# A change to a kernel

A Trainium2 kernel in raw Bass. Each change is traced through the code before it is run; then its result is given, and at the end why.

## The inputs

From the reference program:

~~~python
D_MODEL = 1024
BATCH = 1
SEQ = 2048
DEPTH = 1
D_MIX = D_MODEL
DN_WIDTH = D_MIX // 2
DN_HEADS = 4
DN_HEAD_DIM = DN_WIDTH // DN_HEADS
DN_CONV = 4
DN_CHUNK = 64
CF_WIDTH = D_MIX - DN_WIDTH
CF_KERNEL = 31
IN_COLS = 4 * DN_WIDTH + 2 * DN_HEADS + 2 * CF_WIDTH
N_GROUPS = 8
EXPERTS_PER_GROUP = 8
N_EXPERTS = N_GROUPS * EXPERTS_PER_GROUP
TOP_K = 2
D_EXPERT = D_MODEL // 2
MOE_BLOCK = 128
EPS = 1e-6
N_MOD = 6
kernel_name = "hybrid_deltanet_conformer_hmoe_block"
F32 = jnp.float32
_drawn_inputs = setup_inputs
def setup_inputs(seed: int = 0) -> dict:
    key = jax.random.key(seed)
    ks = jax.random.split(key, 32)
    L, D = DEPTH, D_MODEL
    nrm = lambda k, shape, s: jax.random.normal(k, shape, F32) * s
    gain = lambda k, shape: 1.0 + 0.02 * jax.random.normal(k, shape, F32)
    dt = jnp.exp(jax.random.uniform(ks[7], (L, DN_HEADS), F32) * (math.log(0.1) - math.log(1e-3)) + math.log(1e-3))
    return {
        "x": nrm(ks[0], (BATCH, SEQ, D), 1.0),
        "c": nrm(ks[1], (BATCH, D), 1.0),
        "w_ada": nrm(ks[2], (L, D, N_MOD * D), 0.5 * D ** -0.5),
        "b_ada": nrm(ks[3], (L, N_MOD * D), 0.02),
        "norm_pre_mix": gain(ks[4], (L, D)),
        "norm_post_mix": gain(ks[5], (L, D)),
        "w_in": nrm(ks[6], (L, D, IN_COLS), D ** -0.5),
        "dn_conv_w": nrm(ks[8], (L, DN_CONV, 3 * DN_WIDTH), DN_CONV ** -0.5),
        "dn_a_log": jnp.log(jax.random.uniform(ks[9], (L, DN_HEADS), F32, 1.0, 16.0)),
        "dn_dt_bias": dt + jnp.log(-jnp.expm1(-dt)),
        "dn_norm_w": gain(ks[10], (L, DN_HEAD_DIM)),
        "cf_pw1_b": nrm(ks[11], (L, 2 * CF_WIDTH), 0.02),
        "cf_dw_w": nrm(ks[12], (L, CF_KERNEL, CF_WIDTH), CF_KERNEL ** -0.5),
        "cf_dw_b": nrm(ks[13], (L, CF_WIDTH), 0.02),
        "cf_ln_w": gain(ks[14], (L, CF_WIDTH)),
        "cf_ln_b": nrm(ks[15], (L, CF_WIDTH), 0.02),
        "w_out": nrm(ks[16], (L, D_MIX, D), D_MIX ** -0.5),
        "norm_pre_ffn": gain(ks[17], (L, D)),
        "norm_post_ffn": gain(ks[18], (L, D)),
        "w_router_group": nrm(ks[19], (L, D, N_GROUPS), D ** -0.5),
        "b_router_group": nrm(ks[20], (L, N_GROUPS), 0.01),
        "w_router_expert": nrm(ks[21], (L, D, N_EXPERTS), D ** -0.5),
        "b_router_expert": nrm(ks[22], (L, N_EXPERTS), 0.01),
        "w_gate": nrm(ks[23], (L, N_EXPERTS, D, D_EXPERT), D ** -0.5),
        "w_up": nrm(ks[24], (L, N_EXPERTS, D, D_EXPERT), D ** -0.5),
        "w_down": nrm(ks[25], (L, N_EXPERTS, D_EXPERT, D), D_EXPERT ** -0.5),
    }
def setup_inputs(seed=0):
    import zlib
    import numpy as np
    out = dict(_drawn_inputs(seed))
    spreads = {}
    factors = {'cf_ln_b': 2.693, 'norm_post_ffn': 8.0, 'b_router_expert': 2.887}
    for name, (base, spread) in spreads.items():
        noise = np.random.default_rng([zlib.crc32(name.encode()), seed]).standard_normal(out[name].shape)
        drawn = base * np.exp(spread * noise) if base else spread * noise
        out[name] = __import__('jax').numpy.asarray(drawn.astype(out[name].dtype))
    for name, factor in factors.items():
        out[name] = (out[name] * factor).astype(out[name].dtype)
    return out
~~~

## The kernel

This version passes the check below. Parts that the changes do not touch are left out, as marked.

~~~python
from contextlib import ExitStack
import numpy as np
import concourse.bass as bass
from concourse import mybir
from concourse.alu_op_type import AluOpType as ALU
P = 128
SEQ, D = 2048, 1024
NCH = SEQ // P
KD = D // P
HEADS, HD = 4, 128
DNW = HEADS * HD
CFW = D - DNW
CFG = CFW // P
DNT, CFT = 4, 31
QKVG = 3 * DNW // P
COL_Z, COL_BA, COL_CFA, COL_CFB = 3 * DNW, 4 * DNW, 4 * DNW + 2 * HEADS, 4 * DNW + 2 * HEADS + CFW
IN_COLS = COL_CFB + CFW
LEVELS = 7
# ... lines 19 to 21 left out
DE = 512
KE = DE // P
# ... lines 24 to 38 left out
CH_DWB = CH_CFW + CFG * CFT
CH_LNW, CH_LNB = CH_DWB + CFG, CH_DWB + 2 * CFG
CH_COLS = CH_DWB + 3 * CFG
C_ID, C_UI, C_US, C_LS, C_ONE, C_LV = 0, 1, 2, 3, 4, 5
# ... lines 43 to 51 left out
def build_setup(nc, ctx, t, dram):
    with ExitStack() as own:
# ... lines 54 to 86 left out
        def _(act):
# ... lines 88 to 99 left out
            act.dma_start(t.wout[:], dram["w_out"]).then_inc(w_in_loaded, 16)
# ... lines 101 to 124 left out
        def _(dve):
# ... lines 126 to 141 left out
            dve.tensor_copy(t.B1[:], cols[:, 0, :])
# ... lines 143 to 150 left out
def build_mixer(nc, t, dram):
    sems = []
    with ExitStack() as own:
# ... lines 154 to 158 left out
        xin = sb("xin", [P, D])
        junk = sb("junk", [P, D], BF16)
        hT = sb("hT", [P, KD, P])
        pre = sb("pre", [P, QKVG, DNT - 1 + P])
        cfpre = sb("cfpre", [P, CFG, CFT - 1 + P])
        cv = sb("cv", [P, QKVG, P])
        cvf = sb("cvf", [P, CFG, P])
        glut = sb("glut", [P, CFG, P])
        zg = sb("zg", [P, HEADS, HD])
# ... lines 168 to 174 stand in the diff
        kw, bv = sb("kw", [P, HEADS, HD]), sb("bv", [P, HEADS, HD])
        EU, KT, attnT = sb("EU", [P, HEADS, P]), sb("KT", [P, HEADS, P]), sb("attnT", [P, HEADS, P])
        Kl = [sb("Kl0", [P, HEADS, P]), sb("Kl1", [P, HEADS, P])]
# ... lines 178 to 180 left out
        lnsq = sq[:, 0:CFG, :]
        lnr = sb("lnr", [P, P])
        (ss0, rs0, ss1, rs1, ss2, rs2, v0, v1, v2) = (small[:, n:n + 1] for n in range(9))
# ... lines 184 to 196 left out
        pj = [ps("pj0_ps", [P, 4, P]), ps("pj1_ps", [P, 4, P])]
        misc = ps("misc_ps", [P, 512])
        b5, b6, b7 = (ps(f"dn{n}_ps", [P, HEADS, P]) for n in range(3))
        wideT = wide[:].rearrange("p (k c) -> p k c", k=KD)
        m_ssq, m_gate, m_ba = misc[:, 0:8], misc[:, 8:20], misc[:, 24:32]
        m_mean, m_var, m_lg = misc[:, 128:256], misc[:, 256:384], misc[:, 384:384 + NR]
        (x_loaded, x_ss, x_var, x_rstd, xn_ready, xnT_ps, hT_ready) = map(sem, (
            "x_loaded", "x_ss", "x_var", "x_rstd", "xn_ready", "xnT_ps", "hT_ready"))
        (cfa_ps, cfb_ps, q_ps, k_ps, v_ps, z_ps, ba_ps) = map(sem, (
            "cfa_ps", "cfb_ps", "q_ps", "k_ps", "v_ps", "z_ps", "ba_ps"))
        (cfa_evac, cfb_evac, q_evac, k_evac, v_evac, z_evac) = map(sem, (
# ... lines 208 to 210 left out
        (ba_biased, ba_neg, ba_exp, ba_ln, beta_den, softplus, g_ready, gU_ready, dec_ps, gates_ps,
         dec_exp, gates_exp, EU_ready, nbe_ready) = map(sem, (
            "ba_biased", "ba_neg", "ba_exp", "ba_ln", "beta_den", "softplus", "g_ready", "gU_ready",
            "dec_ps", "gates_ps", "dec_exp", "gates_exp", "EU_ready", "nbe_ready"))
        (qkv_act, qk_sq, kv_ps, ssq_ps, ssn_ready, rqk_ready, khat_ready, bv_ready, kw_ready, kdec_ready,
         khatT_ps, khatT_ready, kk_ps, attn_ps, KT_ready, attnT_ready) = map(sem, (
# ... lines 217 to 221 left out
        (wT_ps, nwT_ready, oS_ps, vn_ps, vn_ready, oa_ps, dS_ps, S_decayed, S_ready, o_step, o_ss, o_rs,
         o_gated, oT_ps, oT_ready) = map(sem, (
            "wT_ps", "nwT_ready", "oS_ps", "vn_ps", "vn_ready", "oa_ps", "dS_ps", "S_decayed", "S_ready",
            "o_step", "o_ss", "o_rs", "o_gated", "oT_ps", "oT_ready"))
        (mean_ps, xc_ready, xc_sq, var_ps, lnr_var, lnr_ready, cfn_ready, cf_ready) = map(sem, (
            "mean_ps", "xc_ready", "xc_sq", "var_ps", "lnr_var", "lnr_ready", "cfn_ready", "cf_ready"))
        (xr_loaded, mix_ps, mix_ss, mix_var, mix_rstd, mix_normed, x1_ready, x1_ss, x1_var, x1_rstd,
         h2n_ready, x1_out, h2n_out, h2T_ps, h2T_ready, lg_ps, lg_ready, lg_out, pstep, consts_set) = map(sem, (
            "xr_loaded", "mix_ps", "mix_ss", "mix_var", "mix_rstd", "mix_normed", "x1_ready", "x1_ss",
            "x1_var", "x1_rstd", "h2n_ready", "x1_out", "h2n_out", "h2T_ps", "h2T_ready", "lg_ps",
            "lg_ready", "lg_out", "pool_step", "consts_set"))
        ident = t.cst[:, C_ID, :]
        xd = dram["x"].rearrange("(n p) d -> n p d", p=P)
        x1d = dram["x1"].rearrange("(n p) d -> n p d", p=P)
        h2d = dram["h2"].rearrange("(n p) d -> n p d", p=P)
        def chunk(ap, i):
            return ap[bass.ds(i, 1)].rearrange("o p d -> (o p) d")
        ITEMS = ((COL_CFA, 1, cfa_ps, v_evac, 0), (COL_CFB, 0, cfb_ps, z_evac, 0),
                 (0, 1, q_ps, cfa_evac, 1), (DNW, 0, k_ps, cfb_evac, 1), (2 * DNW, 1, v_ps, q_evac, 1))
        block = own.enter_context(nc.Block())
        @block.sync
        def _(sp):
            def load_x(j):
                sp.wait_ge(xnT_ps, j)
                sp.dma_start(xin[:], chunk(xd, j)).then_inc(x_loaded, 16)
            def load_xr(i):
                sp.wait_ge(x1_out, 16 * i)
                sp.wait_ge(x1_rstd, i)
                sp.wait_ge(h2n_ready, i)
                sp.dma_start(x1[:], chunk(xd, i)).then_inc(xr_loaded, 16)
            def stores(i):
# ... lines 253 to 255 left out
                sp.dma_start(chunk(h2d, i), h2n[:]).then_inc(h2n_out, 16)
                sp.wait_ge(lg_ready, i + 1)
                sp.dma_start(chunk(dram["lg"], i), lgs[:]).then_inc(lg_out, 16)
            load_x(0)
            load_x(1)
            with sp.Fori(0, NCH - 2) as i:
                load_xr(i)
                load_x(i + 2)
                stores(i)
            for i in (NCH - 2, NCH - 1):
                load_xr(i)
                stores(i)
            sp.wait_ge(x1_out, 16 * NCH)
            sp.wait_ge(h2n_out, 16 * NCH)
            sp.wait_ge(lg_out, 16 * NCH)
        @block.tensor
# ... lines 272 to 280 stand in the diff
                    col, bank, written, reader, same = ITEMS[g // 4]
                    if g == 0:
                        pe.wait_ge(hT_ready, j + 1)
                    if g % 4 == 0:
                        pe.wait_ge(reader, j + same)
                    for k in range(KD):
                        mm = pe.matmul(pj[bank][:, g % 4, :], t.win[:, k, col + (g % 4) * P:col + (g % 4 + 1) * P],
                                       hT[:, k, :], start=(k == 0), stop=(k == KD - 1))
                    if g % 4 == 3:
                        mm.then_inc(written, 1)
            def project_z(j):
                pe.wait_ge(k_evac, j + 1)
                for k in range(KD):
                    mm = pe.matmul(pj[0][:].rearrange("p a b -> p (a b)"), hT[:, k, :], t.win[:, k, COL_Z:COL_Z + DNW],
# ... lines 295 to 300 stand in the diff
                mm.then_inc(ba_ps, 1)
            def decays(j):
                pe.wait_ge(gU_ready, j + 1)
                pe.wait_ge(oT_ready, j)
                pe.matmul(b7[:], t.cst[:, C_LS, :], gU[:], start=True, stop=True).then_inc(dec_ps, 1)
                pe.matmul(m_gate[:, 0:4], t.cst[:, C_UI, :], g4, start=True, stop=True)
                pe.matmul(m_gate[:, 4:8], t.cst[:, C_LS, :], g4, start=True, stop=True)
                pe.matmul(m_gate[:, 8:12], t.cst[:, C_ONE, :], g4, start=True, stop=True).then_inc(gates_ps, 1)
            def keys(i):
# ... lines 310 to 312 left out
                for h in range(HEADS):
                    pe.transpose(b5[:, h, :], qkvT[:, HEADS + h, :], ident)
                for h in range(HEADS):
# ... lines 316 to 322 stand in the diff
            def ln_mean(i):
                pe.wait_ge(cf_tap, CFT * (i + 1))
                pe.wait_ge(ssn_ready, i + 1)
                for g in range(CFG):
                    mm = pe.matmul(m_mean, t.cst[:, C_ONE, :], cvf[:, g, :], start=(g == 0), stop=(g == CFG - 1))
                mm.then_inc(mean_ps, 1)
            def ln_var(i):
                pe.wait_ge(xc_sq, i + 1)
                for g in range(CFG):
                    mm = pe.matmul(m_var, t.cst[:, C_ONE, :], lnsq[:, g, :], start=(g == 0), stop=(g == CFG - 1))
                mm.then_inc(var_ps, 1)
            def scores(i):
# ... lines 335 to 343 left out
            def level_p(i, l):
                pe.wait_ge(mask_done, i * LEVELS + l + 1)
                if l > 0:
                    pe.wait_ge(t_ready, i * (LEVELS - 1) + l)
# ... lines 348 to 352 left out
            def level_tn(i, l):
                pe.wait_ge(p_ready, i * LEVELS + l + 1)
                if l == 0:
                    pe.wait_ge(attnT_ready, i + 1)
                else:
                    pe.wait_ge(n_ready, i * LEVELS + l)
# ... lines 359 to 362 left out
                for h in range(HEADS):
                    mm = pe.matmul(b7[:, h, :], Pm[:, h, :], ident if l == 0 else N[:, h, :], start=True, stop=True)
                mm.then_inc(pn_ps, 1)
            def scan(i, j):
                pe.wait_ge(n_ready, LEVELS * (i + 1))
                pe.wait_ge(kw_ready, i + 1)
                for h in range(HEADS):
                    mm = pe.matmul(b5[:, h, :], kw[:, h, :], N[:, h, :], start=True, stop=True)
# ... lines 371 to 381 left out
                for h in range(HEADS):
                    mm = pe.matmul(b6[:, h, :], khat[:, h, :], vn[:, h, :], start=True, stop=True)
                mm.then_inc(dS_ps, 1)
                for h in range(HEADS):
                    mm = pe.matmul(b5[:, h, :], attnT[:, h, :], vn[:, h, :], start=True, stop=True)
                mm.then_inc(oa_ps, 1)
            def head_transposes(i):
                pe.wait_ge(o_gated, i + 1)
# ... lines 390 to 460 stand in the diff
                act.wait_ge(x_loaded, 16 * (j + 1))
                act.wait_ge(x_rstd, j)
                act.activation(junk[:], xin[:], ACT.Square, accum_out=ss0).then_inc(x_ss, 1)
            def front_hT(j):
# ... lines 465 to 479 stand in the diff
                    ins = act.activation(glut[:, g, :], pj[0][:, g, :], ACT.Tanh,
                                         bias=t.halfb[:, CFG + g:CFG + g + 1], scale=0.5)
                ins.then_inc(cfb_evac, 1)
            def front_qkv(j, n, written, evac):
                act.wait_ge(written, j + 1)
                if n == 0:
                    act.wait_ge(halo_dn, j + 1)
                bank = pj[1 - n % 2]
                act.copy(pre[:, 4 * n:4 * n + 4, DNT - 1:], bank[:]).then_inc(evac, 1)
            def front_z(j):
                act.wait_ge(z_ps, j + 1)
                act.wait_ge(o_gated, j)
                act.activation(zg[:], pj[0][:], ACT.Silu).then_inc(z_evac, 1)
            def front_gates(j):
                act.wait_ge(ba_neg, j + 1)
                act.wait_ge(beta_den, j)
                act.activation(e8, en, ACT.Exp).then_inc(ba_exp, 1)
                act.wait_ge(ba_exp, j + 1)
                act.activation(l4, e8[:, 4:8], ACT.Ln, bias=1.0).then_inc(ba_ln, 1)
            def front_decays(j):
                act.wait_ge(dec_ps, j + 1)
                act.wait_ge(attnT_ready, j)
                act.activation(EU[:], b7[:], ACT.Exp).then_inc(dec_exp, 1)
                act.wait_ge(gates_ps, j + 1)
                act.wait_ge(S_decayed, j)
                act.wait_ge(o_step, 2 * j)
                act.activation(ex, m_gate, ACT.Exp).then_inc(gates_exp, 1)
            def qkv(i):
                act.wait_ge(dn_tap, 12 * (i + 1))
# ... lines 509 to 516 stand in the diff
                act.copy(khatT[:], b5[:]).then_inc(khatT_ready, 1)
            def ln_square(i):
                act.wait_ge(xc_ready, i + 1)
                act.wait_ge(ssq_ps, i + 1)
                act.activation(lnsq, xc[:], ACT.Square).then_inc(xc_sq, 1)
            def ln_act(i):
                act.wait_ge(cfn_ready, i + 1)
                act.wait_ge(lg_ps, i)
                for g in range(CFG):
                    ins = act.activation(mixT[:, HEADS + g, :], xc[:, g, :], ACT.Silu,
                                         bias=t.chp[:, CH_LNB + g:CH_LNB + g + 1],
                                         scale=t.chp[:, CH_LNW + g:CH_LNW + g + 1])
                ins.then_inc(cf_ready, 1)
            def scan(i):
                act.wait_ge(wT_ps, i + 1)
                act.copy(nwT[:], b5[:]).then_inc(nwT_ready, 1)
                act.wait_ge(vn_ps, i + 1)
                act.copy(vn[:], b6[:]).then_inc(vn_ready, 1)
# ... lines 535 to 543 stand in the diff
                act.wait_ge(h2T_ps, i + 1)
                for k in range(KD):
# ... lines 546 to 588 stand in the diff
                pool.wait_ge(after, j + 1)
                pool.tensor_tensor(mid, src, eps_d, ALU.add).then_inc(var, 1)
                pool.wait_ge(var, j + 1)
                pool.tensor_tensor(dst, mid, hp[:, 0:1], ALU.pow).then_inc(done, 1)
            def front_rstd(j):
                pool.wait_ge(xn_ready, j)
                rsqrt_row(ss0, v0, rs0, x_ss, x_var, x_rstd, j)
            def front_z(j):
                pool.wait_ge(z_evac, j + 1)
                pool.tensor_tensor(zg[:], zg[:], over_heads(t.dnn[:], HEADS), ALU.mult).then_inc(z_ready, 1)
            def front_gU(j):
                pool.wait_ge(g_ready, j + 1)
                pool.wait_ge(p1_ps, LEVELS * j)
                pool.tensor_tensor(gU[:], over_heads(t.cst[:, C_UI, :], HEADS), over_cols(g4, P),
                                   ALU.mult).then_inc(gU_ready, 1)
            def front_EU(j):
                pool.wait_ge(dec_exp, j + 1)
                pool.tensor_tensor(EU[:], EU[:], over_heads(t.cst[:, C_UI, :], HEADS), ALU.mult).then_inc(EU_ready, 1)
            def keys(i):
                pool.wait_ge(ssn_ready, i + 1)
                pool.wait_ge(o_rs, i)
                pool.tensor_tensor(rqk, ssn, hp[:, 0:8], ALU.pow).then_inc(rqk_ready, 1)
                pool.wait_ge(khat_ready, i + 1)
                pool.wait_ge(nbe_ready, i + 1)
                pool.tensor_tensor(kw[:], khat[:], over_cols(nbe, P), ALU.mult).then_inc(kw_ready, 1)
            def key_decay(i):
                pool.wait_ge(khatT_ps, i + 1)
                pool.wait_ge(kw_ready, i + 1)
                pool.tensor_tensor(khat[:], khat[:], over_cols(ex[:, 4:8], P), ALU.mult).then_inc(kdec_ready, 1)
            def mask(i, l):
# ... lines 619 to 621 left out
                else:
                    pool.wait_ge(p1_ps, i * LEVELS + max(l - 1, 0))
                pool.tensor_tensor(Kl[l % 2][:], KT[:], over_heads(t.cst[:, C_LV + l, :], HEADS),
                                   ALU.mult).then_inc(mask_done, 1)
            def ln_rstd(i):
                pool.wait_ge(lnr_var, i + 1)
                pool.tensor_tensor(lnr[:], lnr[:], hp[:], ALU.pow).then_inc(lnr_ready, 1)
            def state(i):
                pool.wait_ge(vn_ps, i + 1)
                pool.wait_ge(oS_ps, i + 1)
                pool.tensor_tensor(S[:], S[:], over_cols(ex[:, 8:12], P), ALU.mult).then_inc(S_decayed, 1)
            def head_rstd(i):
# ... lines 634 to 645 left out
            pool.memset(eps_d, D * EPS)
            pool.memset(eps_hd2, HD * HD * EPS)
            pool.memset(S[:], 0.0)
# ... lines 649 to 687 stand in the diff
                dve.wait_ge(x_rstd, j + 1)
# ... lines 689 to 695 stand in the diff
                else:
                    dve.wait_ge(v_evac, j)
                    dve.wait_ge(dn_tap, 12 * j)
                    dve.tensor_copy(pre[:, :, 0:DNT - 1], pre[:, :, P:P + DNT - 1]).then_inc(halo_dn, 1)
                    dve.wait_ge(cf_tap, CFT * j)
                    dve.tensor_copy(cfpre[:, :, 0:CFT - 1], cfpre[:, :, P:P + CFT - 1]).then_inc(halo_cf, 1)
            def front_glu(j):
                dve.wait_ge(cfa_evac, j + 1)
                dve.wait_ge(cfb_evac, j + 1)
                dve.wait_ge(halo_cf, j + 1)
                new = cfpre[:, :, CFT - 1:]
                dve.scalar_tensor_tensor(new, glut[:], 1.0, new, ALU.add, ALU.mult).then_inc(glu_done, 1)
            def cf_rounds(j, first, last):
                for r in range(first, last):
# ... lines 710 to 713 left out
                    else:
                        dve.wait_ge(cf_tap, j * CFT + r)
                    for g in range(CFG):
                        w = t.chp[:, CH_CFW + g * CFT + r:CH_CFW + g * CFT + r + 1]
                        src = cfpre[:, g, r:r + P]
                        if r == 0:
                            ins = dve.tensor_scalar(cvf[:, g, :], src, w, t.chp[:, CH_DWB + g:CH_DWB + g + 1],
                                                    ALU.mult, ALU.add)
                        else:
                            ins = dve.scalar_tensor_tensor(cvf[:, g, :], src, w, cvf[:, g, :], ALU.mult, ALU.add)
                    ins.then_inc(cf_tap, 1)
            def dn_conv(j, n, evac):
# ... lines 726 to 731 stand in the diff
                        dve.wait_ge(dn_tap, j * 12 + n * DNT + r)
                    for g in range(4 * n, 4 * n + 4):
                        w = t.chp[:, CH_DNW + g * DNT + r:CH_DNW + g * DNT + r + 1]
                        src = pre[:, g, r:r + P]
                        if r == 0:
                            ins = dve.tensor_scalar(cv[:, g, :], src, w, None, ALU.mult)
                        else:
                            ins = dve.scalar_tensor_tensor(cv[:, g, :], src, w, cv[:, g, :], ALU.mult, ALU.add)
                    ins.then_inc(dn_tap, 1)
            def front_ba(j):
                dve.wait_ge(ba_ps, j + 1)
                dve.wait_ge(ba_exp, j)
                dve.tensor_tensor(bal, m_ba, t.babias[:], ALU.add).then_inc(ba_biased, 1)
                dve.wait_ge(ba_biased, j + 1)
                dve.tensor_scalar(en[:, 0:4], bal[:, 0:4], -1.0, None, ALU.mult)
                dve.scalar_tensor_tensor(en[:, 4:8], bal[:, 4:8], -1.0, bal[:, 4:8], ALU.mult, ALU.min).then_inc(ba_neg, 1)
            def front_g(j):
# ... lines 749 to 757 left out
            def front_nbe(j):
                dve.wait_ge(gates_exp, j + 1)
                dve.wait_ge(g_ready, j + 1)
                dve.scalar_tensor_tensor(nbe, beta, -1.0, ex[:, 0:4], ALU.mult, ALU.mult).then_inc(nbe_ready, 1)
            def keys(i):
                dve.wait_ge(ssq_ps, i + 1)
                dve.tensor_scalar(ssn, m_ssq, EPS, None, ALU.add).then_inc(ssn_ready, 1)
            def khats(i):
                dve.wait_ge(kv_ps, i + 1)
                dve.wait_ge(g_ready, i + 1)
                dve.tensor_tensor(bv[:], b6[:], over_cols(beta, P), ALU.mult).then_inc(bv_ready, 1)
                dve.wait_ge(rqk_ready, i + 1)
                dve.wait_ge(dS_ps, i)
                dve.tensor_tensor(khat[:], b5[:], over_cols(rqk[:, 4:8], P), ALU.mult).then_inc(khat_ready, 1)
            def ln_center(i):
                dve.wait_ge(mean_ps, i + 1)
                dve.wait_ge(cf_ready, i)
                dve.scalar_tensor_tensor(xc[:], over_heads(m_mean, CFG), -1.0 / CFW, cvf[:], ALU.mult,
                                         ALU.add).then_inc(xc_ready, 1)
            def ln_eps(i):
                dve.wait_ge(var_ps, i + 1)
                dve.wait_ge(cfn_ready, i)
                dve.tensor_scalar(lnr[:], m_var, 1.0 / CFW, EPS, ALU.mult, ALU.add).then_inc(lnr_var, 1)
            def ln_scale(i):
                dve.wait_ge(lnr_ready, i + 1)
                dve.wait_ge(xc_sq, i + 1)
                dve.tensor_tensor(xc[:], xc[:], over_heads(lnr[:], CFG), ALU.mult).then_inc(cfn_ready, 1)
            def scores(i):
# ... lines 786 to 792 left out
            def level_p(i, l):
                dve.wait_ge(p1_ps, i * LEVELS + l + 1)
# ... lines 795 to 797 left out
                else:
                    dve.wait_ge(pn_ps, i * LEVELS + l)
                dve.tensor_tensor(Pm[:], b5[:], over_cols(beta, P), ALU.mult).then_inc(p_ready, 1)
            def level_t(i, l):
                if l < LEVELS - 1:
                    dve.wait_ge(tp_ps, i * (LEVELS - 1) + l + 1)
                    if l == 0:
                        dve.wait_ge(o_ss, i)
                    else:
                        dve.wait_ge(t_ready, i * (LEVELS - 1) + l)
                    dve.tensor_tensor(T[:], over_heads(ident, HEADS) if l == 0 else T[:], b6[:],
                                      ALU.subtract).then_inc(t_ready, 1)
            def level_n(i, l):
                dve.wait_ge(pn_ps, i * LEVELS + l + 1)
                if l == 0:
                    dve.wait_ge(vn_ps, i)
                else:
                    dve.wait_ge(n_ready, i * LEVELS + l)
                dve.tensor_tensor(N[:], over_heads(ident, HEADS) if l == 0 else N[:], b7[:],
                                  ALU.subtract).then_inc(n_ready, 1)
            def output(i):
                dve.wait_ge(oS_ps, i + 1)
                dve.wait_ge(mask_done, (i + 1) * LEVELS)
                dve.wait_ge(gates_exp, i + 1)
# ... lines 822 to 827 left out
                dve.tensor_tensor(o1[:], o1[:], b5[:], ALU.add).then_inc(o_step, 1)
                dve.wait_ge(o_step, 2 * i + 2)
                dve.wait_ge(p1_ps, (i + 1) * LEVELS)
# ... lines 831 to 833 left out
            def gate(i):
                dve.wait_ge(o_rs, i + 1)
                dve.tensor_tensor(o1[:], o1[:], over_cols(orr, P), ALU.mult).then_inc(o_scaled, 1)
                dve.wait_ge(z_ready, i + 1)
                dve.wait_ge(o_scaled, i + 1)
# ... lines 839 to 846 stand in the diff
                dve.tensor_tensor(x1[:], x1[:], h2n[:], ALU.add).then_inc(x1_ready, 1)
            def h2(i):
                dve.wait_ge(x1_rstd, i + 1)
                dve.wait_ge(x1_ready, i + 1)
                dve.tensor_scalar(h2n[:], x1[:], rs2, ROOT_D, ALU.mult, ALU.mult).then_inc(h2n_ready, 1)
            def logits(i):
                dve.wait_ge(lg_ps, i + 1)
# ... lines 854 to 859 stand in the diff
            cf_rounds(0, 0, CFT)
# ... lines 861 to 922 stand in the diff
    with ExitStack() as own:
        def sb(name, shape, dt=F32):
# ... lines 925 to 927 left out
        lg = sb("lg_all", [P, NCH, NR])
        ids0 = sb("ids0", [P, NCH, 2], I32)
        io8 = sb("io8", [P, 2, NG])
        iop = sb("iop", [P, 1])
        gm, gs, m1, m2, ix, ew, dk = (sb(n, [P, NCH]) for n in ("gm", "gs", "m1", "m2", "ix", "ew", "dk"))
        ge, eq, ohg, sel, oh1, oh2, sel2 = (sb(n, [P, NCH, NG]) for n in ("ge", "eq", "ohg", "sel", "oh1", "oh2", "sel2"))
        M1, M2, MM, CC, V = (sb(n, [P, NCH, NG, EPG]) for n in ("M1", "M2", "MM", "CC", "V"))
# ... lines 935 to 937 left out
        di, rowi = sb("di", [P, NCH], I32), sb("rowi", [P, NCH], I32)
        dest = sb("dest", [P, NCH, 2], U32)
# ... lines 940 to 943 left out
        rk = own.enter_context(nc.psum_tensor("rank_ps", [P, NCH * NE], F32))
# ... lines 945 to 953 left out
        def _(sp):
# ... lines 955 to 960 left out
            sp.wait_ge(scattered, 16 * 2 * NCH)
# ... lines 962 to 964 left out
        def _(pool):
# ... lines 966 to 973 left out
            pool.wait_ge(scattered, 16 * 2 * NCH)
# ... lines 975 to 996 left out
        def _(dve):
            count = [0]
            def then(ins):
                count[0] += 1
                ins.then_inc(step, 1)
# ... lines 1002 to 1080 left out
def build_experts(nc, r, t, dram):
    with ExitStack() as own:
# ... lines 1083 to 1091 left out
        hs, hT = two(sb, "hid", [P, DE]), two(sb, "hidT", [P, KE, P])
        y = two(sb, "y", [P, D])
        gcol, scol = two(sb, "gather_rows", [P, 1], U32), two(sb, "scatter_rows", [P, 1], U32)
        gu = [own.enter_context(nc.psum_tensor(f"gu{u}_ps", [P, D], F32)) for u in range(2)]
# ... lines 1096 to 1104 left out
        ident = t.cst[:, C_ID, :]
# ... lines 1106 to 1109 left out
        def _(sp):
            pairs = pairs_of(sp)
            landed = [sp.alloc_register("gate_up_landed"), sp.alloc_register("down_landed")]
            def load(i, u):
# ... lines 1114 to 1117 left out
                first = isinstance(i, int)
# ... lines 1119 to 1174 left out
        def _(pe):
# ... lines 1176 to 1199 left out
            def down(i, u, slot, half):
# ... lines 1201 to 1203 left out
                pe.wait_ge(yh_read, 4 * i + max(2 * u + half - 1, 0) if u or half else 4 * i)
# ... lines 1205 to 1227 left out
        def _(act):
            pairs = pairs_of(act)
            def x_evac(i, u):
                act.wait_ge(xT_ps[u], i + 1)
                act.wait_ge(up_ps[u], i)
                for k in range(KD):
                    ins = act.activation(xT[u][:, k, :], gu[u][:, k * P:(k + 1) * P], ACT.Identity,
                                         bias=t.B2[:, k:k + 1], scale=t.A2[:, k:k + 1])
                ins.then_inc(xT_ready[u], 1)
# ... lines 1237 to 1240 left out
            def hid_evac(i, u):
                act.wait_ge(hidT_ps[u], i + 1)
                act.wait_ge(yh_ps, 4 * i)
                act.copy(hT[u][:], hp[u][:]).then_inc(hidT_ready[u], 1)
# ... lines 1245 to 1254 left out
        def _(dve):
# ... lines 1256 to 1260 left out
            def y_evac(i, u, half):
                dve.wait_ge(yh_ps, 4 * i + 2 * u + half + 1)
                dve.wait_ge(y_out[u], 16 * i)
                dve.tensor_copy(y[u][:, half * 512:(half + 1) * 512], yp[half][:]).then_inc(yh_read, 1)
# ... lines 1265 to 1273 left out
def build_combine(nc, r, t, dram):
    with ExitStack() as own:
# ... lines 1276 to 1287 left out
        y_in, x_in, first, moe, ss_done, var_done, rs_done, scaled, added, stored = (two(sem, n) for n in (
# ... lines 1289 to 1326 left out
        def _(dve):
            dve.wait_ge(g2_in, 16)
            with dve.Fori(0, TURNS) as i:
                for u in range(2):
# ... lines 1331 to 1333 left out
                    dve.tensor_scalar(oo[u][:], yy[u][:, 0, :], w[:, 0:1], None, ALU.mult).then_inc(first[u], 1)
# ... lines 1335 to 1414 left out
~~~

## The check

Each version is built for the chip and then run in the instruction-level simulator with its race detector on. The run must end, and the outputs must be finite and agree with the reference within bounds. A version can fail by a data race, a semaphore race, a deadlock, NaN or inf, wrong values, a read of memory that it has not written, or a refusal by the build. The simulator fills memory that was never written with NaN and refuses most reads of bytes that still belong to an earlier tile. The race detector takes semaphore waits and drains, with what follows from them, as order. Queue order serves between TensorE's matmuls and transposes, except in the row-tile case below; on another engine it does not order a compute instruction's write after an earlier compute instruction's read, whatever the distance. It also counts as data races, when nothing orders them, two engines on one PSUM bank and 32-partition quadrant, reads included; two matmuls from different row tiles of one tiling mode into one bank and quadrant; and two Pool instructions in which different Q7 cores both read or both write the same 16 partitions, the cores being counted from each operand's start partition. A wait on an engine's compute instruction covers its earlier compute instructions. Most reads of SBUF or PSUM bytes last written under another tensor's name are refused, padding included.

## Change 1, to the kernel above

~~~diff
--- before.py
+++ after.py
@@ -168,7 +168,7 @@
         small = sb("small", [P, 96])
         qkvT = sb("qkvT", [P, QKVG, P])
         h2n = sb("h2n", [P, D])
-        sq = h2n[:].rearrange("p (g c) -> p g c", g=2 * HEADS)
+        sq = cv[:, 0:2 * HEADS, :]
         x1 = sb("x1", [P, D])
         mixT = sb("mixT", [P, KD, P])
         khat, khatT = sb("khat", [P, HEADS, HD]), sb("khatT", [P, HEADS, P])
@@ -272,9 +272,10 @@
         def _(pe):
             def front_transposes(j):
                 pe.wait_ge(xn_ready, j + 1)
-                pe.wait_ge(hT_ready, j)
+                pe.wait_ge(v_evac, j)
+                pe.wait_ge(z_evac, j)
                 for k in range(KD):
-                    mm = pe.transpose(wideT[:, k, :], xin[:, k * P:(k + 1) * P], ident)
+                    mm = pe.transpose(pj[1 - k // 4][:, k % 4, :], xin[:, k * P:(k + 1) * P], ident)
                 mm.then_inc(xnT_ps, 1)
             def project(j, first, last):
                 for g in range(first, last):
@@ -295,6 +296,8 @@
                                    start=(k == 0), stop=(k == KD - 1))
                 mm.then_inc(z_ps, 1)
                 pe.wait_ge(lnr_var, j)
+                if not isinstance(j, int) or j > 1:
+                    pe.wait_ge(lg_ready, j - 1)
                 for k in range(KD):
                     mm = pe.matmul(m_ba, hT[:, k, :], t.win[:, k, COL_BA:COL_BA + 2 * HEADS],
                                    start=(k == 0), stop=(k == KD - 1))
@@ -316,7 +319,7 @@
                     mm = pe.transpose(b6[:, h, :], qkvT[:, 2 * HEADS + h, :], ident)
                 mm.then_inc(kv_ps, 1)
                 pe.wait_ge(qk_sq, i + 1)
-                pe.wait_ge(lg_ready, i)
+                pe.wait_ge(gates_exp, i + 1)
                 for h in range(2 * HEADS):
                     mm = pe.matmul(m_ssq[:, h:h + 1], sq[:, h, :], t.cst[:, C_ONE, 0:1], start=True, stop=True)
                 mm.then_inc(ssq_ps, 1)
@@ -390,71 +393,80 @@
                 for h in range(HEADS):
                     mm = pe.transpose(b7[:, h, :], o1[:, h, :], ident)
                 mm.then_inc(oT_ps, 1)
-            def project_out(i, fronts):
-                pe.wait_ge(hT_ready, fronts)
-                pe.wait_ge(cf_ready, i + 1)
-                pe.wait_ge(oT_ready, i + 1)
+            def project_out(i, first, last):
+                if first:
+                    pe.wait_ge(cf_ready, i + 1)
+                    pe.wait_ge(h2T_ready, i)
+                else:
+                    pe.wait_ge(oT_ready, i + 1)
                 for half in range(2):
-                    for k in range(KD):
+                    for k in range(first, last):
                         mm = pe.matmul(wide[:, half * 512:(half + 1) * 512], mixT[:, k, :],
-                                       t.wout[:, k, half * 512:(half + 1) * 512], start=(k == 0), stop=(k == KD - 1))
-                mm.then_inc(mix_ps, 1)
-            def router(i, fronts):
+                                       t.wout[:, k, half * 512:(half + 1) * 512], start=(k == HEADS), stop=(k == HEADS - 1))
+                if not first:
+                    mm.then_inc(mix_ps, 1)
+            def router_transposes(i):
                 pe.wait_ge(h2n_ready, i + 1)
                 hv = h2n[:].rearrange("p (q k) -> p k q", k=KD)
                 for k in range(KD):
                     mm = pe.transpose(wideT[:, k, :], hv[:, k, :], ident)
                 mm.then_inc(h2T_ps, 1)
+            def router(i, lns):
                 pe.wait_ge(h2T_ready, i + 1)
-                pe.wait_ge(gates_exp, fronts)
+                pe.wait_ge(lnr_var, lns)
                 for k in range(KD):
                     mm = pe.matmul(m_lg, mixT[:, k, :], t.wr[:, k, :], start=(k == 0), stop=(k == KD - 1))
                 mm.then_inc(lg_ps, 1)
-            pe.wait_ge(consts_set, 1)
-            front_transposes(0)
-            project(0, 0, 20)
-            project_z(0)
-            decays(0)
-            with pe.Fori(0, NCH - 1) as i:
+            def turn(i, before, front, ahead):
                 j = i + 1
                 keys(i)
-                pe.wait_ge(h2T_ready, i)
-                front_transposes(j)
+                if front:
+                    project(j, 0, 4)
                 pe.wait_ge(khat_ready, i + 1)
                 for h in range(HEADS):
                     mm = pe.transpose(b5[:, h, :], khat[:, h, :], ident)
                 mm.then_inc(khatT_ps, 1)
                 ln_mean(i)
-                project(j, 0, 4)
+                if front:
+                    project(j, 4, 5)
                 scores(i)
+                if before:
+                    router_transposes(i - 1)
+                if front:
+                    project(j, 5, 7)
                 ln_var(i)
                 for l in range(LEVELS):
                     level_p(i, l)
-                    project(j, 4 + (16 * (2 * l)) // 14, 4 + (16 * (2 * l + 1)) // 14)
+                    if front:
+                        project(j, 7 + (13 * 2 * l) // 14, 7 + (13 * (2 * l + 1)) // 14)
                     level_tn(i, l)
-                    project(j, 4 + (16 * (2 * l + 1)) // 14, 4 + (16 * (2 * l + 2)) // 14)
+                    if front:
+                        project(j, 7 + (13 * (2 * l + 1)) // 14, 7 + (13 * (2 * l + 2)) // 14)
+                    if before and l == 0:
+                        router(i - 1, i + 1)
                 scan(i, j)
-                project_z(j)
+                if front:
+                    project_z(j)
+                if ahead:
+                    front_transposes(i + 2)
+                project_out(i, HEADS, KD)
                 head_transposes(i)
-                project_out(i, j + 1)
-                decays(j)
-                router(i, j + 1)
-            i = NCH - 1
-            keys(i)
-            pe.wait_ge(khat_ready, i + 1)
-            for h in range(HEADS):
-                mm = pe.transpose(b5[:, h, :], khat[:, h, :], ident)
-            mm.then_inc(khatT_ps, 1)
-            ln_mean(i)
-            scores(i)
-            ln_var(i)
-            for l in range(LEVELS):
-                level_p(i, l)
-                level_tn(i, l)
-            scan(i, i)
-            head_transposes(i)
-            project_out(i, NCH)
-            router(i, NCH)
+                project_out(i, 0, HEADS)
+                if front:
+                    decays(j)
+            pe.wait_ge(consts_set, 1)
+            front_transposes(0)
+            project(0, 0, 20)
+            project_z(0)
+            front_transposes(1)
+            decays(0)
+            turn(0, False, True, True)
+            with pe.Fori(1, NCH - 2) as i:
+                turn(i, True, True, True)
+            turn(NCH - 2, True, True, False)
+            turn(NCH - 1, True, False, False)
+            router_transposes(NCH - 1)
+            router(NCH - 1, NCH)
         @block.scalar
         def _(act):
             def front_ss(j):
@@ -465,15 +477,16 @@
                 act.wait_ge(xnT_ps, j + 1)
                 act.wait_ge(ba_ps, j)
                 for k in range(KD):
-                    ins = act.activation(hT[:, k, :], wideT[:, k, :], ACT.Identity, bias=t.B1[:, k:k + 1],
+                    ins = act.activation(hT[:, k, :], pj[1 - k // 4][:, k % 4, :], ACT.Identity, bias=t.B1[:, k:k + 1],
                                          scale=t.A1[:, k:k + 1])
                 ins.then_inc(hT_ready, 1)
-            def front_glu(j):
+            def front_glu_a(j):
                 act.wait_ge(cfa_ps, j + 1)
                 act.wait_ge(halo_cf, j + 1)
                 for g in range(CFG):
                     ins = act.activation(cfpre[:, g, CFT - 1:], pj[1][:, g, :], ACT.Identity, bias=t.halfb[:, g:g + 1], scale=0.5)
                 ins.then_inc(cfa_evac, 1)
+            def front_glu_b(j):
                 act.wait_ge(cfb_ps, j + 1)
                 act.wait_ge(glu_done, j)
                 for g in range(CFG):
@@ -509,8 +522,6 @@
                 act.wait_ge(oS_ps, i)
                 act.activation(qkvT[:], cv[:], ACT.Silu).then_inc(qkv_act, 1)
                 act.wait_ge(qkv_act, i + 1)
-                act.wait_ge(h2n_out, 16 * i)
-                act.wait_ge(h2T_ps, i)
                 act.activation(sq[:], qkvT[:, 0:2 * HEADS, :], ACT.Square).then_inc(qk_sq, 1)
             def khat_evac(i):
                 act.wait_ge(khatT_ps, i + 1)
@@ -535,9 +546,10 @@
             def heads(i):
                 act.wait_ge(oT_ps, i + 1)
                 act.copy(mixT[:, 0:HEADS, :], b7[:]).then_inc(oT_ready, 1)
-            def post(i):
+            def mix_squares(i):
                 act.wait_ge(mix_ps, i + 1)
                 act.activation(junk[:], wide[:], ACT.Square, accum_out=ss1).then_inc(mix_ss, 1)
+            def x1_squares(i):
                 act.wait_ge(x1_ready, i + 1)
                 act.activation(junk[:], x1[:], ACT.Square, accum_out=ss2).then_inc(x1_ss, 1)
             def h2(i):
@@ -546,43 +558,58 @@
                     ins = act.activation(mixT[:, k, :], wideT[:, k, :], ACT.Identity, bias=t.B2[:, k:k + 1],
                                          scale=t.A2[:, k:k + 1])
                 ins.then_inc(h2T_ready, 1)
+            def turn(i, before, front, ahead):
+                j = i + 1
+                if before:
+                    mix_squares(i - 1)
+                    x1_squares(i - 1)
+                khat_evac(i)
+                ln_square(i)
+                if ahead:
+                    front_ss(i + 2)
+                if front:
+                    front_glu_a(j)
+                if before:
+                    h2(i - 1)
+                if front:
+                    front_glu_b(j)
+                ln_act(i)
+                if front:
+                    front_qkv(j, 0, q_ps, q_evac)
+                    front_qkv(j, 1, k_ps, k_evac)
+                    front_qkv(j, 2, v_ps, v_evac)
+                scan(i)
+                if front:
+                    front_z(j)
+                if ahead:
+                    front_hT(i + 2)
+                if front:
+                    front_gates(j)
+                heads(i)
+                if front:
+                    front_decays(j)
+                    qkv(j)
             front_ss(0)
             front_hT(0)
-            front_glu(0)
+            front_glu_a(0)
+            front_glu_b(0)
             front_qkv(0, 0, q_ps, q_evac)
             front_qkv(0, 1, k_ps, k_evac)
             front_qkv(0, 2, v_ps, v_evac)
             front_z(0)
+            front_ss(1)
+            front_hT(1)
             front_gates(0)
             front_decays(0)
-            with act.Fori(0, NCH - 1) as i:
-                j = i + 1
-                qkv(i)
-                front_ss(j)
-                front_hT(j)
-                khat_evac(i)
-                ln_square(i)
-                front_glu(j)
-                ln_act(i)
-                front_qkv(j, 0, q_ps, q_evac)
-                front_qkv(j, 1, k_ps, k_evac)
-                front_qkv(j, 2, v_ps, v_evac)
-                scan(i)
-                front_z(j)
-                heads(i)
-                front_gates(j)
-                post(i)
-                front_decays(j)
-                h2(i)
-            i = NCH - 1
-            qkv(i)
-            khat_evac(i)
-            ln_square(i)
-            ln_act(i)
-            scan(i)
-            heads(i)
-            post(i)
-            h2(i)
+            qkv(0)
+            turn(0, False, True, True)
+            with act.Fori(1, NCH - 2) as i:
+                turn(i, True, True, True)
+            turn(NCH - 2, True, True, False)
+            turn(NCH - 1, True, False, False)
+            mix_squares(NCH - 1)
+            x1_squares(NCH - 1)
+            h2(NCH - 1)
         @block.gpsimd
         def _(pool):
             def rsqrt_row(src, mid, dst, after, var, done, j):
@@ -649,39 +676,39 @@
             pool.memset(pre[:, :, 0:DNT - 1], 0.0)
             pool.memset(cfpre[:, :, 0:CFT - 1], 0.0).then_inc(consts_set, 1)
             pool.wait_ge(consts_set, 1)
-            front_rstd(0)
-            front_z(0)
-            front_gU(0)
-            front_EU(0)
-            with pool.Fori(0, NCH - 1) as i:
+            def turn(i, before, front, ahead):
                 j = i + 1
-                front_rstd(j)
+                if before:
+                    rsqrt_row(ss1, v1, rs1, mix_ss, mix_var, mix_rstd, i - 1)
                 keys(i)
+                if before:
+                    rsqrt_row(ss2, v2, rs2, x1_ss, x1_var, x1_rstd, i - 1)
                 key_decay(i)
                 mask(i, 0)
                 mask(i, 1)
                 ln_rstd(i)
+                if ahead:
+                    front_rstd(i + 2)
                 for l in range(2, LEVELS):
                     mask(i, l)
                 state(i)
                 head_rstd(i)
-                front_z(j)
-                front_gU(j)
-                rsqrt_row(ss1, v1, rs1, mix_ss, mix_var, mix_rstd, i)
-                rsqrt_row(ss2, v2, rs2, x1_ss, x1_var, x1_rstd, i)
-                front_EU(j)
-            i = NCH - 1
-            keys(i)
-            key_decay(i)
-            mask(i, 0)
-            mask(i, 1)
-            ln_rstd(i)
-            for l in range(2, LEVELS):
-                mask(i, l)
-            state(i)
-            head_rstd(i)
-            rsqrt_row(ss1, v1, rs1, mix_ss, mix_var, mix_rstd, i)
-            rsqrt_row(ss2, v2, rs2, x1_ss, x1_var, x1_rstd, i)
+                if front:
+                    front_z(j)
+                    front_gU(j)
+                    front_EU(j)
+            front_rstd(0)
+            front_z(0)
+            front_rstd(1)
+            front_gU(0)
+            front_EU(0)
+            turn(0, False, True, True)
+            with pool.Fori(1, NCH - 2) as i:
+                turn(i, True, True, True)
+            turn(NCH - 2, True, True, False)
+            turn(NCH - 1, True, False, False)
+            rsqrt_row(ss1, v1, rs1, mix_ss, mix_var, mix_rstd, NCH - 1)
+            rsqrt_row(ss2, v2, rs2, x1_ss, x1_var, x1_rstd, NCH - 1)
         @block.vector
         def _(dve):
             def front_xn(j):
@@ -689,7 +716,7 @@
                 dve.wait_ge(x_ss, j + 1)
                 dve.tensor_scalar(xin[:], xin[:], rs0, ROOT_D, ALU.mult, ALU.mult).then_inc(xn_ready, 1)
             def front_halo(j):
-                if isinstance(j, int):
+                if isinstance(j, int) and j == 0:
                     dve.wait_ge(consts_set, 1)
                     dve.engine_nop().then_inc(halo_dn, 1)
                     dve.engine_nop().then_inc(halo_cf, 1)
@@ -726,6 +753,8 @@
                 dve.wait_ge(evac, j + 1)
                 if n == 0:
                     dve.wait_ge(qkv_act, j)
+                    dve.wait_ge(ssq_ps, j)
+                    dve.wait_ge(var_ps, j)
                     dve.wait_ge(halo_dn, j + 1)
                 for r in range(DNT):
                     if r > 0:
@@ -839,8 +868,8 @@
                 dve.tensor_tensor(o1[:], o1[:], zg[:], ALU.mult).then_inc(o_gated, 1)
             def post(i):
                 dve.wait_ge(mix_rstd, i + 1)
-                dve.wait_ge(xc_sq, i + 1)
-                dve.wait_ge(var_ps, i + 1)
+                dve.wait_ge(h2n_out, 16 * i)
+                dve.wait_ge(h2T_ps, i)
                 dve.scalar_tensor_tensor(h2n[:], wide[:], rs1, t.G1[:], ALU.mult, ALU.mult).then_inc(mix_normed, 1)
                 dve.wait_ge(mix_normed, i + 1)
                 dve.wait_ge(xr_loaded, 16 * (i + 1))
@@ -854,6 +883,48 @@
                 dve.wait_ge(lg_out, 16 * i)
                 dve.tensor_tensor(lgs[:], m_lg, t.rbias[:], ALU.add).then_inc(lg_ready, 1)
             o2_ready, o_scaled = sem("o2_ready"), sem("o_scaled")
+            def turn(i, before, front, ahead):
+                j = i + 1
+                keys(i)
+                if front:
+                    front_halo(j)
+                if before:
+                    post(i - 1)
+                khats(i)
+                ln_center(i)
+                if before:
+                    h2(i - 1)
+                scores(i)
+                ln_eps(i)
+                for l in range(LEVELS):
+                    r = 4 * (l - 1)
+                    level_p(i, l)
+                    if front and l > 0:
+                        cf_rounds(j, r, r + 2)
+                    level_t(i, l)
+                    level_n(i, l)
+                    if l == 0:
+                        ln_scale(i)
+                        if before:
+                            logits(i - 1)
+                        if front:
+                            front_glu(j)
+                        if ahead:
+                            front_xn(i + 2)
+                    elif front:
+                        cf_rounds(j, r + 2, r + 4)
+                output(i)
+                if front:
+                    cf_rounds(j, 24, 27)
+                gate(i)
+                if front:
+                    front_ba(j)
+                    front_g(j)
+                    dn_conv(j, 0, q_evac)
+                    dn_conv(j, 1, k_evac)
+                    dn_conv(j, 2, v_evac)
+                    cf_rounds(j, 27, CFT)
+                    front_nbe(j)
             front_xn(0)
             front_halo(0)
             front_glu(0)
@@ -861,62 +932,18 @@
             dn_conv(0, 0, q_evac)
             dn_conv(0, 1, k_evac)
             dn_conv(0, 2, v_evac)
+            front_xn(1)
             front_ba(0)
             front_g(0)
             front_nbe(0)
-            with dve.Fori(0, NCH - 1) as i:
-                j = i + 1
-                keys(i)
-                front_xn(j)
-                khats(i)
-                ln_center(i)
-                front_halo(j)
-                scores(i)
-                ln_eps(i)
-                level_p(i, 0)
-                level_t(i, 0)
-                level_n(i, 0)
-                ln_scale(i)
-                level_p(i, 1)
-                level_t(i, 1)
-                level_n(i, 1)
-                front_glu(j)
-                for l in range(2, LEVELS):
-                    r = 6 * (l - 2)
-                    level_p(i, l)
-                    cf_rounds(j, r, r + 3)
-                    level_t(i, l)
-                    level_n(i, l)
-                    cf_rounds(j, r + 3, r + 6)
-                output(i)
-                cf_rounds(j, 30, CFT)
-                gate(i)
-                dn_conv(j, 0, q_evac)
-                dn_conv(j, 1, k_evac)
-                front_ba(j)
-                front_g(j)
-                post(i)
-                h2(i)
-                front_nbe(j)
-                dn_conv(j, 2, v_evac)
-                logits(i)
-            i = NCH - 1
-            keys(i)
-            khats(i)
-            ln_center(i)
-            scores(i)
-            ln_eps(i)
-            for l in range(LEVELS):
-                level_p(i, l)
-                level_t(i, l)
-                level_n(i, l)
-                if l == 0:
-                    ln_scale(i)
-            output(i)
-            gate(i)
-            post(i)
-            h2(i)
-            logits(i)
+            turn(0, False, True, True)
+            with dve.Fori(1, NCH - 2) as i:
+                turn(i, True, True, True)
+            turn(NCH - 2, True, True, False)
+            turn(NCH - 1, True, False, False)
+            post(NCH - 1)
+            h2(NCH - 1)
+            logits(NCH - 1)
     nc.clear_and_free_semaphores(sems)
     nc.all_engine_barrier()
 def build_routing(nc, r, t, dram):
~~~

### Trace

1. Hunks in order.
- `sq` moves from a view of `h2n` to `cv[:, 0:8, :]`; `lnsq` follows it.
- `front_transposes` writes `pj[1]` (k 0..3) and `pj[0]` (k 4..7) instead of `wide`. It waits on `v_evac` and `z_evac`.
- `project_z` gains a `lg_ready` wait before `m_ba`. `keys` waits on `gates_exp` instead of `lg_ready`.
- `project_out` is split in two and `router` is split from `router_transposes`. The PE turn runs `router_transposes` and `router` of chunk i-1 inside turn i and `front_transposes(i + 2)` after `project_z`.
- ACT: `front_hT` reads `pj`, `front_glu` and `post` are split, `qkv` drops its `h2n_out` and `h2T_ps` waits, and the turn is new.
- Pool: new turn.
- DVE: `front_halo` tests j == 0, `dn_conv` gains `ssq_ps` and `var_ps`, `post` swaps its waits, and the turn is new.
- The SP block is in no hunk.

2. `sq` in `cv`. `qkv(i)` runs Silu on `cv`, waits `qkv_act`, then writes `sq`. Could the write meet a reader of `cv`? The only reader is that Silu, which is waited for. PE reads `sq` after `qk_sq`. ACT writes `lnsq` after `ssq_ps, i + 1`. PE reads it after `xc_sq`. DVE rewrites `cv` for chunk j after `ssq_ps, j` and `var_ps, j`. The bytes keep the tensor name `cv`, and all of them are written by `dn_conv` first. The chain is complete.

3. `pj` as transpose target. For chunk 1 in the prologue, `v_evac` >= 1 frees `pj[1]` and `z_evac` >= 1 frees `pj[0]`. ACT evacuates after `xnT_ps`. `project(1, 0, 4)` starts with `hT_ready` >= 2, which covers the reads of both banks, so g = 4 on `pj[0]` is covered too. `hT` is overwritten only after `ba_ps, j`, the last read of the preceding chunk. Ordered.

4. Accumulation in the split `project_out`. k = 4 carries `start`, k = 3 carries `stop`, and each half is its own 2 KiB bank of `wide`. `head_transposes` goes to `b7` in between. Starting in one bank clears no bits in another (the Trainium skill's PSUM page), so the partial sums survive. For i = 0 `h2T_ready` >= 0 passes, and `wide` has no earlier user.

5. The `misc` bank in turn 0. `ssq` waits `gates_exp` >= 1, so ACT has finished with `m_gate`. `ln_mean` waits `ssn_ready`. `ln_var` follows `xc_sq`, which follows the `m_mean` read. `ba` for j = 1 waits `lnr_var` >= 1. With no router in turn 0, skipping `lg_ready` for j = 1 leaves nothing open. For j = 2 in turn 1, `lg_ready` >= 1 precedes the `m_ba` write.

6. Does the prologue end? SP issues `load_x(0)`, then `load_x(1)` after `xnT_ps` >= 1. ACT's `front_ss(1)` needs `x_loaded` >= 32 and `x_rstd` >= 1. Pool's `front_rstd(1)` and DVE's `front_xn(1)` follow. PE's `front_transposes(1)` brings `xnT_ps` to 2. It ends.

7. Turn 0. ACT runs `khat_evac(0)`, `ln_square(0)`, `front_ss(2)`. The last waits `x_loaded` >= 48. SP in its trip 0 runs `load_xr(0)` (waits at 0), then `load_x(2)` (`xnT_ps` >= 2, reached), so 48 arrives. SP then enters `stores(0)`. PE's g = 7 is issued after `level_tn(0, 0)` (7 + 26 // 14 = 8), so `cfb_ps` reaches 2 and `front_glu_b(1)` proceeds. `front_transposes(2)` needs `z_evac` >= 2, from `front_z(1)`, which waits `o_gated` >= 1 from `gate(0)`; that needs only the scan already issued. Turn 0 finishes on the printed lines.

8. Turn 1, the first with `before` and `ahead` both true. ACT order: `mix_squares(0)`, `x1_squares(0)`, `khat_evac(1)`, `ln_square(1)`, `front_ss(3)`, `front_glu_a(2)`, `h2(0)`. Question: can `front_ss(3)` be satisfied before `h2(0)`? It executes `act.wait_ge(x_loaded, 16 * (j + 1))` with j = 3, so 64. Loads 0, 1 and 2 supply 48. The fourth is `load_x(3)`, from SP trip i = 1 (`load_x(i + 2)`).

9. Where is SP? Trip 0 ends with `stores(0)`, whose printed lines include `sp.wait_ge(lg_ready, i + 1)`, that is `lg_ready` >= 1, before the `lg` store. The unseen lines 253 to 255 come before this wait and cannot remove it. SP waits in program order, so trip 1's `load_xr(1)` and `load_x(3)` lie behind it.

10. Who raises `lg_ready` to 1? Among the printed lines only DVE's `logits(0)`, in turn 1 at l = 0, which waits `lg_ps` >= 1. That comes from PE's `router(0, 2)`, issued after `level_tn(1, 0)`. It executes `pe.wait_ge(h2T_ready, i + 1)`, that is 1. `h2T_ready` is raised only by ACT's `h2(0)`, which stands after `front_ss(3)` in the same ACT stream.

11. The cycle is therefore: ACT at `x_loaded` >= 64; SP at `lg_ready` >= 1; DVE at `lg_ps` >= 1; PE at `h2T_ready` >= 1, or stopped earlier behind something also held by ACT; and `h2(0)` behind ACT's wait. Could another path break it? `x_loaded` has one incrementing line, in `load_x`, and SP calls it at 0, 1, then once per trip. Nothing preloads chunk 3. In the old order ACT ran `front_ss(i + 1)` in trip i, and `h2` and the logits of i - 1 had been reached by then; the look-ahead grew by a chunk while SP's order did not change.

12. Remaining places. `mixT`: `h2(i - 1)` overwrites it after the preceding `mix_ps`, and `ln_act(i)` waits `lg_ps, i`; ordered. `h2n`: `post(i - 1)` waits `h2n_out, 16 * (i - 1)` and `h2T_ps`; ordered. `front_halo(1)` copies, as j == 1 is not caught by the new test; it waits `v_evac` >= 1, `dn_tap` >= 12 and `cf_tap` >= 31. Conv rounds: levels 1 to 6 cover rounds 0..23, then 24..26 and 27..30, 31 in all. The operands add no illegal memory.

13. Weighing. The buffer moves found are ordered, and no earlier race appears in the prologue or turn 0. The circular wait of steps 8 to 11 is independent of timing and is met in turn 1. The forecast is that the run stops in deadlock, with ACT at `x_loaded` and SP at `lg_ready`.

Verdict before the run: it deadlocks (chance of passing: 3 in 100).

### Result

The version deadlocked.

~~~text
DeadlockException: Deadlock detected!
simulate(): machine quiescent with 7 timeline(s) still parked — deadlock:
  Core 0: ACT waits for SP, SP waits for DVE, DVE waits for PE, PE waits for ACT.
  The program has branches, so an instruction said to be still to come may never run.
  Core 0: ACT is stuck at I-2320 (RegisterAlu, just before kernel.py:475): x_loaded (Sem114) is 48 and must be >= 64. SP I-354 (DMACopy, kernel.py:246) adds 16 on each pass of its loop, and SP is stuck in that loop at I-5971.
  Core 0: SP is stuck at I-5971 (FusedRegOps, just before kernel.py:258): lg_ready (Sem216) is 0 and must be >= 1. DVE I-3479 (TensorTensor, kernel.py:884) would add 1, but comes 1 instruction after I-3478, where DVE is stuck; 3 more instructions would add to it.
  Core 0: DVE is stuck at I-3478 (EventSemaphore, just before kernel.py:884): lg_ps (Sem215) is 0 and must be >= 1. PE I-1183 (Matmult, kernel.py:418) would add 1, but comes 8 instructions after I-1175, where PE is stuck; 3 more instructions would add to it.
  Core 0: PE is stuck at I-1175 (EventSemaphore, just before kernel.py:418): h2T_ready (Sem214) is 0 and must be >= 1. ACT I-2337 (Activation, kernel.py:558) would add 1, but comes 14 instructions after I-2320, where ACT is stuck; 3 more instructions would add to it.
  Core 0: PL is stuck at I-2627 (TensorTensor, kernel.py:617): x_ss (Sem115) is 3 and must be >= 4. ACT I-2322 (Activation, kernel.py:475) would add 1, but comes 1 instruction after I-2320, where ACT is stuck.
~~~

## Trying a fix

Steps 8 to 11 found this cycle: ACT holds at `x_loaded` 48 of 64, SP at `lg_ready` 0 of 1, DVE at `lg_ps` 0, PE at `h2T_ready` 0. SP must issue each `load_x` one trip sooner, which keeps the look-ahead.

~~~diff
--- before.py
+++ after.py
@@ -259,9 +259,10 @@
             load_x(0)
             load_x(1)
-            with sp.Fori(0, NCH - 2) as i:
+            load_x(2)
+            with sp.Fori(0, NCH - 3) as i:
                 load_xr(i)
-                load_x(i + 2)
+                load_x(i + 3)
                 stores(i)
-            for i in (NCH - 2, NCH - 1):
+            for i in (NCH - 3, NCH - 2, NCH - 1):
                 load_xr(i)
                 stores(i)
~~~

`load_x(3)` now waits only for `xnT_ps` >= 3, raised late in turn 0, and comes before `stores(0)`. The loads still number 16, and `xin` keeps its one-chunk guard. What the deadlock may have hidden is a race in later turns, such as ACT's rewrites of `junk` by `front_ss` after `x1_squares`, or one resting on unprinted waits. The printed dependencies otherwise close, so a pass is likelier than not. Chance of passing: 79 in 100.

The patched version failed with a data race.

~~~text
RaceCondition: Single-core race (core 0)
WRITE(junk) without proper synchronization with prior op WRITE(junk) which is Activation instruction #92, but this WRITE is only synchronized with Activation instructions through #91.
Prior Instruction I-2318 : ACT Activation wait:S[x1_ready]>=R[Activation_Activation___fori_2310_i_snap_2313] out=[dt.bfloat16@junk_set:[[1024, 128], [1, 1024]], dt.float32@small_set+4:[[96, 128], [1, 1]]] in=[dt.float32@x1_set:[[1024, 128], [1, 1024]], 0, 1, 0] func=ActivationFunctionType.Square  update:S[x1_ss]++1
Current Instruction I-2334 : ACT Activation wait:S[x_rstd]>=R[Activation_tmp_2331] out=[dt.bfloat16@junk_set:[[1024, 128], [1, 1024]], dt.float32@small_set:[[96, 128], [1, 1]]] in=[dt.float32@xin_set:[[1024, 128], [1, 1024]], 0, 1, 0] func=ActivationFunctionType.Square  update:S[x_ss]++1
~~~

### A second try, on top of the first

The first fault is gone: ACT passes `x_loaded` in turn 1, and a race now shows. The message names two writes of `junk` on ACT: I-2318, waiting `x1_ready`, is `x1_squares(i - 1)`; I-2334, waiting `x_rstd`, is `front_ss(i + 2)`. The second is ordered only through Activation instruction #91, the first being #92. The new ACT turn puts `front_ss` in the same turn as `x1_squares`, with `khat_evac` and `ln_square` between. Their `khatT_ps` and `xc_ready` follow `post(i - 1)` but not `x1_ss`; `x_rstd` >= i + 2 comes from an earlier turn. The old order had `h2(i)`, whose `h2T_ps` follows `x1_rstd`, in between. A repair must supply a wait for `x1_ss` >= i before `front_ss(i + 2)`. Placing it there leaves `khat_evac` unheld. `mix_squares` is already ordered through `mix_ps`.

~~~diff
--- before.py
+++ after.py
@@ -568,4 +568,5 @@
                 ln_square(i)
                 if ahead:
+                    act.wait_ge(x1_ss, i)
                     front_ss(i + 2)
                 if front:
~~~

`x1_squares(i - 1)` raises `x1_ss` to exactly i, so the wait covers that write of `junk` and is always met; in turn 0 it asks for 0. It depends on nothing later, so no new cycle arises, and the next increment comes after it in ACT order. The rest of turn 1 and the last two turns have not been run, and unprinted waits could still leave a write unordered there. The printed buffers appear covered, so a pass is likely. Chance of passing: 81 in 100.

The patched version passed the check.

The runs confirm that the loads close the deadlock and the wait the race; neither ran on a chip. The patches cure both, keeping the look-ahead. The wait orders two writes to `junk`, which no printed line reads, so it meets the check's rule without changing a value that the printed lines use. "SP must issue each `load_x`" is wrong: chunks 0 and 1 stay put. "The printed dependencies otherwise close" was wrong too: the missing order on `junk` can be read from the printed lines. Neither repair is a "must": by the printed order, moving `front_ss(i + 2)` behind `h2(i - 1)` on ACT would serve for both faults (untested).

## Why change 1 failed

Two rules decide the case. Each queue meets its waits in program order, so a load must not stand behind a wait that depends on work queued after its consumer. Before the change ACT's look-ahead was one chunk, and `h2` and the logits that `stores` needs came before the next wait for a load. These are hardware semaphore waits, so a chip would hang too; the Trainium skill's page "Debugging Trainium Hangs" lists unsatisfiable waits as a cause.

The second rule is the race detector's: two ACT writes of the same bytes need a semaphore order here, since their place in one queue was not accepted. No wait had been written for `junk`; `h2` gave that order by standing between the two squares, and the change moved it behind them; the wait for the load still gave it, as `load_x(i + 2)` stood behind `load_xr(i)`'s `x1_rstd` wait on SP, until the first patch issued the load a trip sooner.

The trace in hindsight. The forecast was right, by the real cause: steps 8 to 11 give the reported cycle, with 48 against 64.

Two side claims are false. Step 2: "The only reader is that Silu"; `dn_conv` also reads `cv` in `scalar_tensor_tensor`, covered by `act.wait_ge(dn_tap, 12 * (i + 1))`. Step 7: "that needs only the scan already issued"; `gate(0)` also waits two semaphores from Pool: `o_rs`, delivered in turn 0, and `z_ready`, raised already by the prologue's `front_z(0)`.

Step 9 argued soundly that SP's unseen lines in `stores` cannot remove the `lg_ready` wait. The result settles step 11's doubt: PE stood at `h2T_ready` itself, not earlier.

The trace did not look at `junk`. Step 12 goes through the remaining buffers without it, though step 8 lists its writers in their new order. That race came with the first patch, which took `load_x(i + 2)` out from behind `load_xr(i)`'s `x1_rstd` wait. The buffer moves also stand in the patched version.

To carry over. When a pipeline's look-ahead grows by a chunk, trace the queue that issues the load: check that none of its earlier waits depends on work queued behind the consumer's wait for that load. Then check scratch tiles too: a reordered queue can lose an order that only an instruction in between supplied.
